# A change to a kernel

A Trainium2 kernel in Tile for eight cores. Each change is traced through the code before it is run; then its result is given, and at the end why.

## The inputs

From the reference program:

~~~python
D_MODEL = 2048
BATCH = 1
SEQ = 1024
DEPTH = 1
MIX_W = D_MODEL
ATT_W = MIX_W // 2
HEAD_DIM = 128
N_ATT_HEADS = ATT_W // HEAD_DIM
CONV_W = MIX_W // 4
CONV_TAPS = 3
POOL_W = MIX_W - ATT_W - CONV_W
POOL_WINDOWS = (2, 4, 8, 16)
POOL_GROUP = POOL_W // len(POOL_WINDOWS)
Q_BLOCK = 128
LN_EPS = 1e-5
DEEPNORM_ALPHA = (2 * DEPTH) ** 0.25
DEEPNORM_BETA = (8 * DEPTH) ** -0.25
IN_WIDTHS = (ATT_W, ATT_W, ATT_W, ATT_W, N_ATT_HEADS,
             CONV_W, CONV_W, CONV_W, CONV_W, POOL_W, POOL_W)
IN_W = sum(IN_WIDTHS)
IN_SPLITS = tuple(sum(IN_WIDTHS[:i + 1]) for i in range(len(IN_WIDTHS) - 1))
kernel_name = "hybrid_fox_shortconv_pool_deepnorm"
_drawn_inputs = setup_float32
def setup_float32(seed: int = 0) -> dict:
    key = jax.random.key(0)
    ks = jax.random.split(key, 10)
    x = jax.random.normal(ks[0], (BATCH, SEQ, D_MODEL), jnp.float32)
    w_in = jax.random.normal(ks[1], (DEPTH, D_MODEL, IN_W), jnp.float32) * D_MODEL ** -0.5
    b_f = jax.random.uniform(ks[2], (DEPTH, N_ATT_HEADS), jnp.float32, 1.0, 4.0)
    conv_w = jax.random.normal(ks[3], (DEPTH, CONV_TAPS, CONV_W), jnp.float32) * CONV_TAPS ** -0.5
    pool_w = jax.random.normal(ks[4], (DEPTH, len(POOL_WINDOWS), POOL_GROUP, POOL_GROUP),
                               jnp.float32) * POOL_GROUP ** -0.5
    pool_scale = 1.0 + 0.1 * jax.random.normal(ks[5], (DEPTH, POOL_W), jnp.float32)
    w_out = jax.random.normal(ks[6], (DEPTH, MIX_W, D_MODEL), jnp.float32) * (
        MIX_W ** -0.5 * DEEPNORM_BETA)
    ln_g = 1.0 + 0.1 * jax.random.normal(ks[7], (DEPTH, D_MODEL), jnp.float32)
    ln_b = 0.02 * jax.random.normal(ks[8], (DEPTH, D_MODEL), jnp.float32)
    return {"x": x, "w_in": w_in, "b_f": b_f, "conv_w": conv_w, "pool_w": pool_w,
            "pool_scale": pool_scale, "w_out": w_out, "ln_g": ln_g, "ln_b": ln_b}
def setup_float32(seed=0):
    import zlib
    import numpy as np
    out = dict(_drawn_inputs(seed))
    spreads = {}
    factors = {'pool_scale': 4.361, 'ln_b': 2.873}
    for name, (base, spread) in spreads.items():
        noise = np.random.default_rng([zlib.crc32(name.encode()), seed]).standard_normal(out[name].shape)
        drawn = base * np.exp(spread * noise) if base else spread * noise
        out[name] = __import__('jax').numpy.asarray(drawn.astype(out[name].dtype))
    for name, factor in factors.items():
        out[name] = (out[name] * factor).astype(out[name].dtype)
    return out
def setup_inputs():
    return {k: jnp.asarray(v).astype(jnp.bfloat16) for k, v in setup_float32(0).items()}
~~~

## The kernel

This version passes the check below.

~~~python
import numpy as np
import ml_dtypes
import concourse.bass as bass
import concourse.tile as tile
from concourse import mybir
BF = mybir.dt.bfloat16
F32 = mybir.dt.float32
ALU = mybir.AluOpType
ACTF = mybir.ActivationFunctionType
ALPHA = 2.0 ** 0.25
SCALE = 128 ** -0.5
NEG = -1.0e30
def input_shard_spec():
    return {}
def _tables():
    bf = ml_dtypes.bfloat16
    idt = np.arange(128)
    ident = np.eye(128, dtype=np.float32)
    upper = (idt[:, None] <= idt[None, :]).astype(np.float32)
    cb = np.concatenate([ident, upper, np.ones((128, 128), np.float32)], 1).astype(bf)
    mask = np.where(idt[None, :] <= idt[:, None], 0.0, NEG).astype(np.float32)
    group = (idt[:, None] % 32 == idt[None, :] % 32).astype(np.float32) * 0.25
    cf = np.concatenate([mask, group], 1).astype(np.float32)
    band = np.zeros((8, 128, 3, 128), np.float32)
    tp = idt[:, None]
    t = idt[None, :]
    for r in range(8):
        w = (2, 4, 8, 16)[r // 2]
        inw = (tp <= t) & (tp > t - w)
        band[r, :, 0] = inw / np.minimum(t + 1, w) - (tp == t)
        band[r, :, 1] = inw / float(w) - (tp == t)
        band[r, :, 2] = ((tp - 128) > t - w) / float(w)
    return cb, cf, band.reshape(8, 128, 384).astype(bf)
def kernel(tc, ins, outs):
    nc = tc.nc
    x, w_in, w_out = ins["x"], ins["w_in"], ins["w_out"]
    out = outs[0]
    cb_np, cf_np, band_np = _tables()
    cb_d = nc.inline_tensor(cb_np, name="cb_tab")
    cf_d = nc.inline_tensor(cf_np, name="cf_tab")
    band_d = nc.inline_tensor(band_np, name="band_tab")
    nc.scalar.preload_act_table_set("natural_log_exp_and_others")
    ps = nc.sync.partition_id()
    pa = nc.scalar.partition_id()
    w3 = w_in[0].rearrange("(k p) n -> p k n", p=128)
    with (
        tc.sbuf_pool(name="over", bufs=1) as ovp,
        tc.tile_pool(name="dr", bufs=1, space=bass.MemoryType.DRAM) as drp,
        tc.sbuf_pool(name="const", bufs=1) as cpool,
        tc.sbuf_pool(name="work", bufs=2) as wp,
        tc.psum_pool(name="ps", bufs=1) as pp,
    ):
        yrA = [cpool.tile([128, 8, 32], BF, name=f"yrA{p}") for p in range(4)]
        yrB = [cpool.tile([128, 8, 32], BF, name=f"yrB{p}") for p in range(4)]
        ysA = [cpool.tile([128, 8, 32], BF, name=f"ysA{p}") for p in range(4)]
        ysB = [cpool.tile([128, 8, 32], BF, name=f"ysB{p}") for p in range(4)]
        og = [drp.tile([256, 2048], BF, name=f"og{p}") for p in range(3)]
        ogs = cpool.tile([128, 8, 512], BF, name="ogs")
        xn = [cpool.tile([128, 16, 256], BF, name=f"xn{p}") for p in range(4)]
        osrc = [cpool.tile([128, 512], BF, name=f"osrc{p}") for p in range(4)]
        xs = [ovp.tile([128, 2048], BF, name=f"xs{b}", offset=b * 4096) for b in range(8)]
        wpu = ovp.tile([128, 16, 128], BF, name="wpu", offset=32768)
        wpuT = ovp.tile([128, 16, 128], BF, name="wpuT", offset=32768 + 4096)
        wo = [ovp.tile([128, 8, 2048], BF, name="wo0", offset=0), ovp.tile([128, 8, 2048], BF, name="wo1", offset=32768)]
        cb = cpool.tile([128, 384], BF, name="cb")
        cf = cpool.tile([128, 256], F32, name="cf")
        wnat = cpool.tile([128, 16, 385], BF, name="wnat")
        wq = cpool.tile([128, 16, 128], BF, name="wq")
        wk = cpool.tile([128, 16, 128], BF, name="wk")
        wc1 = cpool.tile([128, 16, 128], BF, name="wc1")
        wc2 = cpool.tile([128, 16, 128], BF, name="wc2")
        pw = cpool.tile([128, 64], BF, name="pw")
        psc = cpool.tile([128, 64], BF, name="psc")
        bf_t = cpool.tile([128, 1], BF, name="bf_t")
        band = cpool.tile([128, 384], BF, name="band")
        cw = cpool.tile([128, 3], BF, name="cw")
        xres = cpool.tile([128, 4, 512], BF, name="xres")
        gb = cpool.tile([128, 2, 512], BF, name="gb")
        ident, upper, ones = cb[:, 0:128], cb[:, 128:256], cb[:, 256:384]
        maskt, grp = cf[:, 0:128], cf[:, 128:256]
        def ldx(eng, b):
            eng.dma_start(out=xs[b][:], in_=x[0, b * 128:(b + 1) * 128, :])
        nc.scalar.dma_start(out=cb[:], in_=cb_d[:, :])
        ldx(nc.sync, 0)
        ldx(nc.scalar, 1)
        nc.sync.dma_start(out=wk[:], in_=w3[:, :, bass.ds(ps * 128 + 1024, 128)])
        ldx(nc.scalar, 2)
        ldx(nc.sync, 3)
        nc.scalar.dma_start(out=wq[:], in_=w3[:, :, bass.ds(pa * 128, 128)])
        nc.sync.dma_start(out=wpu[:], in_=w3[:, :, bass.ds((ps // 2) * 128 + 6152, 128)])
        nc.scalar.dma_start(out=pw[:], in_=ins["pool_w"][0, bass.ds(pa // 2, 1), :, bass.ds((pa % 2) * 64, 64)].rearrange("g c d -> (g c) d"))
        nc.scalar.dma_start(out=psc[:], in_=ins["pool_scale"][0:1, bass.ds(pa * 64, 64)].broadcast_to([128, 64]))
        nc.sync.dma_start(out=wnat[:, :, 0:128], in_=w3[:, :, bass.ds(ps * 128 + 2048, 128)])
        nc.sync.dma_start(out=wnat[:, :, 192:256], in_=w3[:, :, bass.ds(ps * 64 + 6664, 64)])
        nc.sync.dma_start(out=wnat[:, :, 384:385], in_=w3[:, :, bass.ds(ps + 4096, 1)])
        nc.sync.dma_start(out=bf_t[:], in_=ins["b_f"][0:1, bass.ds(ps, 1)].broadcast_to([128, 1]))
        nc.sync.dma_start(out=cf[:], in_=cf_d[:, :])
        nc.sync.dma_start(out=band[:], in_=band_d[bass.ds(ps, 1), :, :].rearrange("r p c -> (r p) c"))
        nc.sync.dma_start(out=wnat[:, :, 256:384], in_=w3[:, :, bass.ds(ps * 128 + 3072, 128)])
        nc.sync.dma_start(out=wc1[:, :, 0:64], in_=w3[:, :, bass.ds(ps * 64 + 4616, 64)])
        nc.sync.dma_start(out=wc1[:, :, 64:128], in_=w3[:, :, bass.ds(ps * 64 + 4104, 64)])
        nc.sync.dma_start(out=cw[64:128, :], in_=ins["conv_w"][0, :, bass.ds(ps * 64, 64)].rearrange("j c -> c j"))
        nc.sync.dma_start(out=wc2[:, :, 0:64], in_=w3[:, :, bass.ds(ps * 64 + 5128, 64)])
        nc.sync.dma_start(out=wc2[:, :, 64:128], in_=w3[:, :, bass.ds(ps * 64 + 5640, 64)])
        for b in range(4, 8):
            ldx(nc.sync, b)
        wo_att = w_out[0, 0:1024, :].rearrange("(r p) n -> p r n", p=128)
        wo_cv = w_out[0, 1024:1536, :].rearrange("(r p) n -> p r n", p=64)
        wo_pl = w_out[0, 1536:2048, :].rearrange("(r p) n -> p r n", p=64)
        xv = x[0].rearrange("(p ri) d -> ri p d", p=4)
        qT = cpool.tile([128, 1024], BF, name="qT")
        kT = cpool.tile([128, 1024], BF, name="kT")
        nat = cpool.tile([128, 8, 192], BF, name="nat")
        ncb = cpool.tile([128, 1024], F32, name="ncb")
        uT = cpool.tile([128, 1026], BF, name="uT")
        nc.vector.memset(uT[64:128, 0:2], 0.0)
        epst = cpool.tile([128, 1], F32, name="epst")
        nc.vector.memset(epst[:], 1e-5)
        onet = cpool.tile([128, 1], F32, name="onet")
        nc.vector.memset(onet[:], 1.0)
        cwf = cpool.tile([128, 3], F32, name="cwf")
        bfn = cpool.tile([128, 1], F32, name="bfn")
        with tc.collective(
            replica_groups=[list(range(8))],
            shared_outs=[t[:] for t in yrA + yrB + og] + [ogs[:]],
            sems=12,
        ) as cc:
            def tr(b):
                p, hb = b // 2, b % 2
                for h in range(2):
                    pt = pp.tile([128, 8, 128], BF, name=f"xtp{b}_{h}", tag="pp", bufs=3)
                    for k in range(8):
                        nc.tensor.transpose(pt[:, k, :], xs[b][:, (h * 8 + k) * 128:(h * 8 + k + 1) * 128], ident)
                    dst = xn[p][:, h * 8:(h + 1) * 8, hb * 128:(hb + 1) * 128]
                    if h == 0:
                        nc.vector.tensor_copy(dst, pt[:])
                    else:
                        nc.scalar.copy(dst, pt[:])
            def fold():
                pws = cpool.tile([128, 64], BF, name="pws")
                nc.vector.tensor_mul(pws[:], pw[:], psc[:])
                for h in range(2):
                    pt = pp.tile([128, 8, 128], BF, name=f"wpt{h}", tag="pp", bufs=3)
                    for k in range(8):
                        nc.tensor.transpose(pt[:, k, :], wpu[:, h * 8 + k, :], ident)
                    if h == 0:
                        nc.vector.tensor_copy(wpuT[:, 0:8], pt[:])
                    else:
                        nc.scalar.copy(wpuT[:, 8:16], pt[:])
                for h in range(2):
                    pw_ps = pp.tile([128, 8, 64], F32, name=f"pwps{h}", tag="pp", bufs=3)
                    for k in range(8):
                        nc.tensor.matmul(pw_ps[:, k, :], lhsT=wpuT[:, h * 8 + k, :], rhs=pws[:], start=True, stop=True)
                    if h == 0:
                        nc.vector.tensor_copy(wnat[:, h * 8:(h + 1) * 8, 128:192], pw_ps[:])
                    else:
                        nc.scalar.copy(wnat[:, h * 8:(h + 1) * 8, 128:192], pw_ps[:])
                nc.vector.tensor_copy(bfn[:], bf_t[:])
            def silu(dst, e, g, one):
                nc.scalar.activation(e, g, ACTF.Exp, scale=-1.0)
                nc.scalar.activation(e, e, ACTF.Ln, bias=one)
                nc.scalar.activation(e, e, ACTF.Exp, scale=-1.0)
                nc.vector.tensor_mul(dst, g, e)
            ncds, sgps, uhs, yps = {}, {}, {}, {}
            def nat_mm(b):
                p, hb = b // 2, b % 2
                acc = pp.tile([128, 512], F32, name=f"nat{b}", tag="pp", bufs=3)
                for k in range(16):
                    nc.tensor.matmul(acc[:, 0:385], lhsT=xn[p][:, k, hb * 128:hb * 128 + 128], rhs=wnat[:, k, :],
                                     start=(k == 0), stop=(k == 15))
                z = wp.tile([128, 1], F32, name="z")
                nc.vector.tensor_add(z[:], acc[:, 384:385], bfn[:])
                za = wp.tile([128, 1], F32, name="za")
                nc.vector.scalar_tensor_tensor(za[:], z[:], -1.0, z[:], ALU.mult, ALU.min)
                nc.scalar.activation(za[:], za[:], ACTF.Exp)
                nc.scalar.activation(za[:], za[:], ACTF.Ln, bias=onet[:])
                eg = wp.tile([128, 192], F32, name="eg")
                sgp = wp.tile([128, 192], BF, name="sgp", bufs=4)
                nc.scalar.copy(nat[:, b, :], acc[:, 0:192])
                silu(sgp[:], eg[:], acc[:, 192:384], onet[:])
                sgps[b] = sgp
                nl = wp.tile([128, 1], F32, name="nl")
                nc.vector.tensor_scalar(nl[:], z[:], -1.0, 0.0, ALU.mult, ALU.max)
                nc.vector.tensor_add(nl[:], nl[:], za[:])
                hi = wp.tile([128, 1], BF, name="hi")
                nc.vector.tensor_copy(hi[:], nl[:])
                hif = wp.tile([128, 1], F32, name="hif")
                nc.vector.tensor_copy(hif[:], hi[:])
                lo = wp.tile([128, 1], F32, name="lo")
                nc.vector.tensor_sub(lo[:], nl[:], hif[:])
                uh = wp.tile([128, 2, 128], BF, name="uh", bufs=3)
                nc.vector.tensor_scalar(uh[:, 0], upper, hif[:], None, ALU.mult)
                nc.vector.tensor_scalar(uh[:, 1], upper, lo[:], None, ALU.mult)
                uhs[b] = uh
            def nat_p0(b):
                uh = uhs[b]
                cps = pp.tile([128, 512], F32, name=f"cps{b}", tag="sm", bufs=2)
                nc.tensor.matmul(cps[:, 0:128], lhsT=ones, rhs=uh[:, 0], start=True, stop=False)
                nc.tensor.matmul(cps[:, 0:128], lhsT=ones, rhs=uh[:, 1], start=False, stop=True)
                sl = slice(b * 128, (b + 1) * 128)
                if b == 0:
                    nc.vector.tensor_copy(ncb[:, sl], cps[:, 0:128])
                else:
                    nc.vector.tensor_scalar(ncb[:, sl], cps[:, 0:128], ncb[:, b * 128 - 1:b * 128], None, ALU.add)
                ncd = wp.tile([128, 128], F32, name="ncd", bufs=4)
                nc.vector.tensor_add(ncd[:], ncb[:, sl], maskt)
                ncds[b] = ncd
                zp = pp.tile([128, 512], F32, name=f"zp{b}", tag="sm", bufs=2)
                bd = band[:, 0:128] if b == 0 else band[:, 128:256]
                nc.tensor.matmul(zp[:, 0:64], lhsT=bd, rhs=nat[:, b, 128:192], start=True, stop=(b == 0))
                if b > 0:
                    nc.tensor.matmul(zp[:, 0:64], lhsT=band[:, 256:384], rhs=nat[:, b - 1, 128:192], start=False, stop=True)
                yp = wp.tile([128, 64], BF, name="yp", bufs=3)
                nc.vector.tensor_mul(yp[:], zp[:, 0:64], sgps[b][:, 0:64])
                yps[b] = yp
            def nat_p1(b):
                p, hb = b // 2, b % 2
                ypt = pp.tile([128, 1024], BF, name=f"ypt{b}", tag="sm", bufs=2)
                nc.tensor.transpose(ypt[0:64, 0:128], yps[b][:], ident)
                nc.scalar.copy(ysB[p][0:64, hb * 4:hb * 4 + 4, :], ypt[0:64, 0:128].rearrange("c (s i) -> c s i", s=4))
            def tproj(p, w, name):
                acc = pp.tile([128, 512], F32, name=f"{name}{p}", tag="pp", bufs=3)
                for k in range(16):
                    nc.tensor.matmul(acc[:, 0:256], lhsT=w[:, k, :], rhs=xn[p][:, k, :], start=(k == 0), stop=(k == 15))
                return acc
            def pk(p):
                acc = tproj(p, wk, "k")
                nc.scalar.copy(kT[:, p * 256:(p + 1) * 256], acc[:, 0:256])
            def pq(p):
                acc = tproj(p, wq, "q")
                nc.scalar.mul(qT[:, p * 256:(p + 1) * 256], acc[:, 0:256], SCALE)
            c1s = {}
            def pc1(p):
                a1 = tproj(p, wc1, "c1")
                c1 = wp.tile([128, 256], F32, name="c1s", bufs=2)
                nc.scalar.copy(c1[:], a1[:, 0:256])
                if p == 0:
                    nc.vector.tensor_copy(cwf[64:128, :], cw[64:128, :])
                c1s[p] = c1
            def pc2(p):
                c1 = c1s[p]
                a2 = tproj(p, wc2, "c2")
                ec = wp.tile([128, 256], F32, name="ec", bufs=1)
                tg = wp.tile([128, 256], F32, name="tg", bufs=1)
                silu(tg[64:128], ec[64:128], a2[64:128, 0:256], onet[64:128])
                o = p * 256
                nc.vector.tensor_mul(uT[64:128, o + 2:o + 258], a2[0:64, 0:256], c1[0:64, :])
                nc.vector.tensor_mul(tg[64:128], tg[64:128], c1[64:128, :])
                yc = wp.tile([128, 256], F32, name="yc", bufs=1)
                nc.vector.tensor_scalar(yc[64:128], uT[64:128, o:o + 256], cwf[64:128, 0:1], None, ALU.mult)
                for j in (1, 2):
                    nc.vector.scalar_tensor_tensor(yc[64:128], uT[64:128, o + j:o + j + 256], cwf[64:128, j:j + 1], yc[64:128],
                                                   ALU.mult, ALU.add)
                nc.vector.tensor_mul(ysB[p][64:128, :, :], yc[64:128].rearrange("c (s i) -> c s i", s=8),
                                     tg[64:128].rearrange("c (s i) -> c s i", s=8))
            prs, rrs, pTs, yas = {}, {}, {}, {}
            def a1(b):
                nk = (b + 1) * 128
                s_ps = pp.tile([128, 1024], F32, name=f"s{b}", tag="s", bufs=1)
                for c0 in range(0, nk, 512):
                    c1 = min(nk, c0 + 512)
                    nc.tensor.matmul(s_ps[:, c0:c1], lhsT=qT[:, b * 128:(b + 1) * 128], rhs=kT[:, c0:c1], start=True, stop=True)
                s_sb = wp.tile([128, 1024], F32, name="ssb")
                mx = wp.tile([128, 2], F32, name="mx")
                if b > 0:
                    nc.vector.tensor_tensor_reduce(s_sb[:, 0:b * 128], s_ps[:, 0:b * 128], ncb[:, 0:b * 128], 1.0, NEG,
                                                   ALU.add, ALU.max, mx[:, 0:1])
                nc.vector.tensor_tensor_reduce(s_sb[:, b * 128:nk], s_ps[:, b * 128:nk], ncds[b][:], 1.0,
                                               mx[:, 0:1] if b > 0 else NEG, ALU.add, ALU.max, mx[:, 1:2])
                nm = wp.tile([128, 1], F32, name="nm")
                nc.vector.tensor_scalar(nm[:], mx[:, 1:2], -1.0, None, ALU.mult)
                pr = wp.tile([128, 1024], BF, name="pr")
                rs = wp.tile([128, 1], F32, name="rs")
                nc.scalar.activation(pr[:, 0:nk], s_sb[:, 0:nk], ACTF.Exp, bias=nm[:], accum_out=rs[:])
                rr = wp.tile([128, 1], F32, name="rr", bufs=3)
                nc.vector.reciprocal(rr[:], rs[:])
                prs[b], rrs[b] = pr, rr
            def a2(b):
                pr = prs[b]
                pT = wp.tile([128, 8, 128], BF, name="pT")
                t_ps = pp.tile([128, 8, 128], BF, name=f"pt{b}", tag="pt", bufs=1)
                for j in range(b + 1):
                    nc.tensor.transpose(t_ps[:, j, :], pr[:, j * 128:(j + 1) * 128], ident)
                n0 = (2 * b + 4) // 3
                nc.vector.tensor_copy(pT[:, 0:n0], t_ps[:, 0:n0])
                if n0 <= b:
                    nc.scalar.copy(pT[:, n0:b + 1], t_ps[:, n0:b + 1])
                pTs[b] = pT
            def a3(b):
                pT = pTs[b]
                yv = pp.tile([128, 512], F32, name=f"yv{b}", tag="sm", bufs=2)
                for j in range(b + 1):
                    nc.tensor.matmul(yv[:, 0:128], lhsT=pT[:, j, :], rhs=nat[:, j, 0:128], start=(j == 0), stop=(j == b))
                ya = wp.tile([128, 128], BF, name="ya")
                nc.vector.scalar_tensor_tensor(ya[:], yv[:, 0:128], rrs[b][:], sgps[b][:, 64:192], ALU.mult, ALU.mult)
                yas[b] = ya
            def a4(b):
                p, hb = b // 2, b % 2
                yat = pp.tile([128, 1024], BF, name=f"yat{b}", tag="sm", bufs=2)
                nc.tensor.transpose(yat[:, 0:128], yas[b][:], ident)
                nc.scalar.copy(ysA[p][:, hb * 4:hb * 4 + 4, :], yat[:, 0:128].rearrange("c (s i) -> c s i", s=4))
            incs = {}
            def send(dst, src, slot):
                incs[slot] = cc.remote_dma_broadcast_einops(dst[:], src[:], remote_sem=cc.sems[slot], rearrange="R p S c -> S p R c")
            def sB(p):
                send(yrB[p], ysB[p], 4 + p)
            def sA(p):
                send(yrA[p], ysA[p], p)
            accs = {}
            def opm(p, a):
                yr = (yrA, yrB)[a][p]
                slot = a * 4 + p
                cc.wait_inc(cc.sems[slot], incs[slot], acquire=[yr[:]])
                if a == 1:
                    accs[p] = pp.tile([128, 512], F32, name=f"op{p}", tag="pp", bufs=3)
                acc = accs[p]
                for r in range(8):
                    for j in range(4):
                        nc.tensor.matmul(acc[j * 32:(j + 1) * 32, :], lhsT=yr[:, r, :],
                                         rhs=wo[a][:, r, j * 512:(j + 1) * 512],
                                         start=(a == 1 and r == 0), stop=(a == 0 and r == 7), tile_position=(0, j * 32))
            def ln(p):
                acc = accs[p]
                zt = wp.tile([128, 512], F32, name="zt")
                nc.vector.scalar_tensor_tensor(zt[:], xres[:, p, :], ALPHA, acc[:], ALU.mult, ALU.add)
                st = wp.tile([128, 6], F32, name="st")
                nc.vector.bn_stats(st[:], zt[:])
                mv = wp.tile([128, 3], F32, name="mv")
                nc.vector.bn_aggr(mv[:, 0:2], st[:])
                nc.vector.tensor_mul(mv[:, 2:3], mv[:, 0:1], mv[:, 0:1])
                gp = pp.tile([128, 512], F32, name=f"gp{p}", tag="sm", bufs=2)
                nc.tensor.matmul(gp[:, 0:3], lhsT=grp, rhs=mv[:], start=True, stop=True)
                gs = wp.tile([128, 4], F32, name="gs")
                nc.vector.tensor_copy(gs[:, 0:3], gp[:, 0:3])
                nc.vector.tensor_add(gs[:, 1:2], gs[:, 1:2], gs[:, 2:3])
                nc.vector.tensor_mul(gs[:, 3:4], gs[:, 0:1], gs[:, 0:1])
                nc.vector.tensor_sub(gs[:, 1:2], gs[:, 1:2], gs[:, 3:4])
                rstd = wp.tile([128, 1], F32, name="rstd")
                nc.scalar.activation(rstd[:], gs[:, 1:2], ACTF.Ln, bias=epst[:])
                nc.scalar.activation(rstd[:], rstd[:], ACTF.Exp, scale=-0.5)
                nc.vector.scalar_tensor_tensor(zt[:], zt[:], gs[:, 0:1], gb[:, 0, :], ALU.subtract, ALU.mult)
                nc.vector.scalar_tensor_tensor(osrc[p][:], zt[:], rstd[:], gb[:, 1, :], ALU.mult, ALU.add)
                if p < 3:
                    incs[8 + p] = cc.remote_dma_broadcast_einops(og[p][:], osrc[p][:], remote_sem=cc.sems[8 + p],
                                                         repeat="R (j i) c -> S (R i) (j c)", sizes=dict(j=4))
                else:
                    incs[8 + p] = cc.remote_dma_broadcast_einops(ogs[:], osrc[p][:], remote_sem=cc.sems[8 + p],
                                                         repeat="R p c -> S p R c")
            def store(p):
                dst = og[p][:] if p < 3 else ogs[:]
                cc.wait_inc(cc.sems[8 + p], incs[8 + p], acquire=[dst])
                if p < 3:
                    nc.sync.dma_start(out=out[0, p * 256:(p + 1) * 256, :], in_=dst)
                else:
                    for j in range(4):
                        (nc.sync, nc.scalar)[j % 2].dma_start(
                            out=out[0, p * 256:(p + 1) * 256, j * 512:(j + 1) * 512].rearrange("(r i) c -> i r c", i=32),
                            in_=ogs[j * 32:(j + 1) * 32])
            def late_loads():
                for q in range(4):
                    sl = slice(q * 2, q * 2 + 2)
                    nc.sync.dma_start(out=wo[1][0:64, sl], in_=wo_pl[:, sl])
                    nc.sync.dma_start(out=wo[1][64:128, sl], in_=wo_cv[:, sl])
                for q in range(4):
                    sl = slice(q * 2, q * 2 + 2)
                    nc.sync.dma_start(out=wo[0][:, sl], in_=wo_att[:, sl])
                for j in range(4):
                    nc.sync.dma_start(out=xres[j * 32:(j + 1) * 32], in_=xv[bass.ds(ps * 32, 32), :, j * 512:(j + 1) * 512])
                    nc.sync.dma_start(out=gb[j * 32:(j + 1) * 32, 0, :], in_=ins["ln_g"][0:1, j * 512:(j + 1) * 512].broadcast_to([32, 512]))
                    nc.sync.dma_start(out=gb[j * 32:(j + 1) * 32, 1, :], in_=ins["ln_b"][0:1, j * 512:(j + 1) * 512].broadcast_to([32, 512]))
            tr(0); tr(1); pk(0); tr(2); tr(3); pk(1); pq(0); pq(1)
            fold()
            nat_mm(0); nat_mm(1); nat_p0(0); a1(0); nat_mm(2); nat_p0(1); nat_p1(0); a1(1); nat_mm(3); a2(0)
            nat_p0(2); nat_p1(1); a3(0); a2(1)
            pc1(0); a4(0); a3(1); a1(2); nat_p0(3); nat_p1(2)
            pc2(0); a4(1); sB(0); sA(0); a2(2); a1(3); nat_p1(3)
            tr(4); tr(5)
            pc1(1); a3(2); a2(3)
            tr(6); tr(7)
            late_loads()
            pc2(1); a4(2); a3(3)
            pk(2); a4(3); sB(1); sA(1)
            pq(2); nat_mm(4); nat_mm(5); nat_p0(4); a1(4)
            pc1(2); nat_p0(5); nat_p1(4); a2(4); a1(5); nat_p1(5)
            pc2(2); a3(4); a2(5)
            pk(3); a4(4); a3(5)
            pq(3); a4(5); sB(2); sA(2)
            opm(0, 1); nat_mm(6); nat_mm(7); nat_p0(6); a1(6)
            opm(0, 0); ln(0); nat_p0(7); nat_p1(6); a2(6); a1(7); nat_p1(7)
            pc1(3); a3(6); a2(7)
            pc2(3); a4(6); a3(7); sB(3)
            opm(1, 1); a4(7); sA(3)
            store(0)
            opm(1, 0); ln(1)
            opm(2, 1); opm(2, 0); ln(2)
            opm(3, 1); opm(3, 0); ln(3)
            store(1); store(2); store(3)
~~~

## The check

Each version is built for the chip and then run in the instruction-level simulator with its race detector on. The run must end, and the outputs must be finite and agree with the reference within bounds. A version can fail by a data race, a semaphore race, a deadlock, NaN or inf, wrong values, a read of memory that it has not written, or a refusal by the build. The simulator fills memory that was never written with NaN and refuses most reads of bytes that still belong to an earlier tile. Tile gives a tile its slot at its first write; tiles of one tag take their slots in the order in which the code first writes them, while other ready work may be reordered; a deadlock over slots is found when the kernel is built.

## Change 1, to the kernel above

~~~diff
--- before.py
+++ after.py
@@ -54,8 +54,8 @@
         yrB = [cpool.tile([128, 8, 32], BF, name=f"yrB{p}") for p in range(4)]
         ysA = [cpool.tile([128, 8, 32], BF, name=f"ysA{p}") for p in range(4)]
         ysB = [cpool.tile([128, 8, 32], BF, name=f"ysB{p}") for p in range(4)]
-        og = [drp.tile([256, 2048], BF, name=f"og{p}") for p in range(3)]
-        ogs = cpool.tile([128, 8, 512], BF, name="ogs")
+        og = [drp.tile([256, 2048], BF, name=f"og{p}") for p in range(2)]
+        ogs = [None, None] + [cpool.tile([128, 8, 512], BF, name=f"ogs{p}") for p in (2, 3)]
         xn = [cpool.tile([128, 16, 256], BF, name=f"xn{p}") for p in range(4)]
         osrc = [cpool.tile([128, 512], BF, name=f"osrc{p}") for p in range(4)]
         xs = [ovp.tile([128, 2048], BF, name=f"xs{b}", offset=b * 4096) for b in range(8)]
@@ -80,6 +80,8 @@
         maskt, grp = cf[:, 0:128], cf[:, 128:256]
         def ldx(eng, b):
             eng.dma_start(out=xs[b][:], in_=x[0, b * 128:(b + 1) * 128, :])
+        warm = cpool.tile([128, 512], BF, name="warm")
+        nc.vector.memset(warm[:], 0.0)
         nc.scalar.dma_start(out=cb[:], in_=cb_d[:, :])
         ldx(nc.sync, 0)
         ldx(nc.scalar, 1)
@@ -87,21 +89,21 @@
         ldx(nc.scalar, 2)
         ldx(nc.sync, 3)
         nc.scalar.dma_start(out=wq[:], in_=w3[:, :, bass.ds(pa * 128, 128)])
+        nc.sync.dma_start(out=wc1[:, :, 0:64], in_=w3[:, :, bass.ds(ps * 64 + 4616, 64)])
+        nc.sync.dma_start(out=wc1[:, :, 64:128], in_=w3[:, :, bass.ds(ps * 64 + 4104, 64)])
+        nc.sync.dma_start(out=wc2[:, :, 0:64], in_=w3[:, :, bass.ds(ps * 64 + 5128, 64)])
+        nc.sync.dma_start(out=wc2[:, :, 64:128], in_=w3[:, :, bass.ds(ps * 64 + 5640, 64)])
+        nc.sync.dma_start(out=cw[64:128, :], in_=ins["conv_w"][0, :, bass.ds(ps * 64, 64)].rearrange("j c -> c j"))
         nc.sync.dma_start(out=wpu[:], in_=w3[:, :, bass.ds((ps // 2) * 128 + 6152, 128)])
-        nc.scalar.dma_start(out=pw[:], in_=ins["pool_w"][0, bass.ds(pa // 2, 1), :, bass.ds((pa % 2) * 64, 64)].rearrange("g c d -> (g c) d"))
-        nc.scalar.dma_start(out=psc[:], in_=ins["pool_scale"][0:1, bass.ds(pa * 64, 64)].broadcast_to([128, 64]))
+        nc.sync.dma_start(out=pw[:], in_=ins["pool_w"][0, bass.ds(ps // 2, 1), :, bass.ds((ps % 2) * 64, 64)].rearrange("g c d -> (g c) d"))
+        nc.sync.dma_start(out=psc[:], in_=ins["pool_scale"][0:1, bass.ds(ps * 64, 64)].broadcast_to([128, 64]))
         nc.sync.dma_start(out=wnat[:, :, 0:128], in_=w3[:, :, bass.ds(ps * 128 + 2048, 128)])
         nc.sync.dma_start(out=wnat[:, :, 192:256], in_=w3[:, :, bass.ds(ps * 64 + 6664, 64)])
         nc.sync.dma_start(out=wnat[:, :, 384:385], in_=w3[:, :, bass.ds(ps + 4096, 1)])
+        nc.sync.dma_start(out=wnat[:, :, 256:384], in_=w3[:, :, bass.ds(ps * 128 + 3072, 128)])
         nc.sync.dma_start(out=bf_t[:], in_=ins["b_f"][0:1, bass.ds(ps, 1)].broadcast_to([128, 1]))
         nc.sync.dma_start(out=cf[:], in_=cf_d[:, :])
         nc.sync.dma_start(out=band[:], in_=band_d[bass.ds(ps, 1), :, :].rearrange("r p c -> (r p) c"))
-        nc.sync.dma_start(out=wnat[:, :, 256:384], in_=w3[:, :, bass.ds(ps * 128 + 3072, 128)])
-        nc.sync.dma_start(out=wc1[:, :, 0:64], in_=w3[:, :, bass.ds(ps * 64 + 4616, 64)])
-        nc.sync.dma_start(out=wc1[:, :, 64:128], in_=w3[:, :, bass.ds(ps * 64 + 4104, 64)])
-        nc.sync.dma_start(out=cw[64:128, :], in_=ins["conv_w"][0, :, bass.ds(ps * 64, 64)].rearrange("j c -> c j"))
-        nc.sync.dma_start(out=wc2[:, :, 0:64], in_=w3[:, :, bass.ds(ps * 64 + 5128, 64)])
-        nc.sync.dma_start(out=wc2[:, :, 64:128], in_=w3[:, :, bass.ds(ps * 64 + 5640, 64)])
         for b in range(4, 8):
             ldx(nc.sync, b)
         wo_att = w_out[0, 0:1024, :].rearrange("(r p) n -> p r n", p=128)
@@ -122,7 +124,7 @@
         bfn = cpool.tile([128, 1], F32, name="bfn")
         with tc.collective(
             replica_groups=[list(range(8))],
-            shared_outs=[t[:] for t in yrA + yrB + og] + [ogs[:]],
+            shared_outs=[t[:] for t in yrA + yrB + og + ogs[2:]],
             sems=12,
         ) as cc:
             def tr(b):
@@ -319,7 +321,8 @@
                         nc.tensor.matmul(acc[j * 32:(j + 1) * 32, :], lhsT=yr[:, r, :],
                                          rhs=wo[a][:, r, j * 512:(j + 1) * 512],
                                          start=(a == 1 and r == 0), stop=(a == 0 and r == 7), tile_position=(0, j * 32))
-            def ln(p):
+            mvs = {}
+            def lna(p):
                 acc = accs[p]
                 zt = wp.tile([128, 512], F32, name="zt")
                 nc.vector.scalar_tensor_tensor(zt[:], xres[:, p, :], ALPHA, acc[:], ALU.mult, ALU.add)
@@ -328,6 +331,9 @@
                 mv = wp.tile([128, 3], F32, name="mv")
                 nc.vector.bn_aggr(mv[:, 0:2], st[:])
                 nc.vector.tensor_mul(mv[:, 2:3], mv[:, 0:1], mv[:, 0:1])
+                mvs[p] = (zt, mv)
+            def lnb(p):
+                zt, mv = mvs[p]
                 gp = pp.tile([128, 512], F32, name=f"gp{p}", tag="sm", bufs=2)
                 nc.tensor.matmul(gp[:, 0:3], lhsT=grp, rhs=mv[:], start=True, stop=True)
                 gs = wp.tile([128, 4], F32, name="gs")
@@ -340,22 +346,22 @@
                 nc.scalar.activation(rstd[:], rstd[:], ACTF.Exp, scale=-0.5)
                 nc.vector.scalar_tensor_tensor(zt[:], zt[:], gs[:, 0:1], gb[:, 0, :], ALU.subtract, ALU.mult)
                 nc.vector.scalar_tensor_tensor(osrc[p][:], zt[:], rstd[:], gb[:, 1, :], ALU.mult, ALU.add)
-                if p < 3:
+                if p < 2:
                     incs[8 + p] = cc.remote_dma_broadcast_einops(og[p][:], osrc[p][:], remote_sem=cc.sems[8 + p],
                                                          repeat="R (j i) c -> S (R i) (j c)", sizes=dict(j=4))
                 else:
-                    incs[8 + p] = cc.remote_dma_broadcast_einops(ogs[:], osrc[p][:], remote_sem=cc.sems[8 + p],
+                    incs[8 + p] = cc.remote_dma_broadcast_einops(ogs[p][:], osrc[p][:], remote_sem=cc.sems[8 + p],
                                                          repeat="R p c -> S p R c")
             def store(p):
-                dst = og[p][:] if p < 3 else ogs[:]
+                dst = og[p][:] if p < 2 else ogs[p][:]
                 cc.wait_inc(cc.sems[8 + p], incs[8 + p], acquire=[dst])
-                if p < 3:
+                if p < 2:
                     nc.sync.dma_start(out=out[0, p * 256:(p + 1) * 256, :], in_=dst)
                 else:
                     for j in range(4):
                         (nc.sync, nc.scalar)[j % 2].dma_start(
                             out=out[0, p * 256:(p + 1) * 256, j * 512:(j + 1) * 512].rearrange("(r i) c -> i r c", i=32),
-                            in_=ogs[j * 32:(j + 1) * 32])
+                            in_=ogs[p][j * 32:(j + 1) * 32])
             def late_loads():
                 for q in range(4):
                     sl = slice(q * 2, q * 2 + 2)
@@ -368,30 +374,33 @@
                     nc.sync.dma_start(out=xres[j * 32:(j + 1) * 32], in_=xv[bass.ds(ps * 32, 32), :, j * 512:(j + 1) * 512])
                     nc.sync.dma_start(out=gb[j * 32:(j + 1) * 32, 0, :], in_=ins["ln_g"][0:1, j * 512:(j + 1) * 512].broadcast_to([32, 512]))
                     nc.sync.dma_start(out=gb[j * 32:(j + 1) * 32, 1, :], in_=ins["ln_b"][0:1, j * 512:(j + 1) * 512].broadcast_to([32, 512]))
+            wps = pp.tile([128, 512], F32, name="wps", tag="pp", bufs=3)
+            for _ in range(14):
+                nc.tensor.matmul(wps[:], lhsT=warm[:, 0:128], rhs=warm[:], start=True, stop=True)
             tr(0); tr(1); pk(0); tr(2); tr(3); pk(1); pq(0); pq(1)
+            pc1(0); pc2(0); pc1(1); pc2(1)
             fold()
             nat_mm(0); nat_mm(1); nat_p0(0); a1(0); nat_mm(2); nat_p0(1); nat_p1(0); a1(1); nat_mm(3); a2(0)
             nat_p0(2); nat_p1(1); a3(0); a2(1)
-            pc1(0); a4(0); a3(1); a1(2); nat_p0(3); nat_p1(2)
-            pc2(0); a4(1); sB(0); sA(0); a2(2); a1(3); nat_p1(3)
-            tr(4); tr(5)
-            pc1(1); a3(2); a2(3)
-            tr(6); tr(7)
+            tr(4)
+            a4(0); a3(1); a1(2); nat_p0(3); nat_p1(2); sB(0)
+            tr(5)
+            a4(1); sA(0); a2(2); a1(3); nat_p1(3); sB(1)
+            pk(2); a3(2); a2(3)
             late_loads()
-            pc2(1); a4(2); a3(3)
-            pk(2); a4(3); sB(1); sA(1)
-            pq(2); nat_mm(4); nat_mm(5); nat_p0(4); a1(4)
+            pq(2); a4(2); a3(3)
+            tr(6); a4(3); sA(1)
+            nat_mm(4); nat_mm(5); nat_p0(4); a1(4)
             pc1(2); nat_p0(5); nat_p1(4); a2(4); a1(5); nat_p1(5)
-            pc2(2); a3(4); a2(5)
+            pc2(2); a3(4); a2(5); sB(2)
+            tr(7)
             pk(3); a4(4); a3(5)
-            pq(3); a4(5); sB(2); sA(2)
+            pq(3); a4(5); sA(2)
             opm(0, 1); nat_mm(6); nat_mm(7); nat_p0(6); a1(6)
-            opm(0, 0); ln(0); nat_p0(7); nat_p1(6); a2(6); a1(7); nat_p1(7)
-            pc1(3); a3(6); a2(7)
-            pc2(3); a4(6); a3(7); sB(3)
-            opm(1, 1); a4(7); sA(3)
-            store(0)
-            opm(1, 0); ln(1)
-            opm(2, 1); opm(2, 0); ln(2)
-            opm(3, 1); opm(3, 0); ln(3)
+            opm(0, 0); nat_p0(7); nat_p1(6); a2(6); a1(7); nat_p1(7)
+            pc1(3); a3(6); lna(0); a2(7)
+            pc2(3); a4(6); sB(3)
+            opm(1, 1); a3(7); opm(1, 0); lnb(0); a4(7); sA(3); lna(1)
+            opm(2, 1); opm(2, 0); lnb(1); store(0); lna(2)
+            opm(3, 1); opm(3, 0); lnb(2); lna(3); lnb(3)
             store(1); store(2); store(3)
~~~

### Trace

1. The hunks in order.
   - `og` falls to two DRAM tiles. `ogs` becomes `[None, None]` plus SBUF tiles `ogs2` and `ogs3`.
   - `warm` [128,512] BF is added with a vector memset.
   - Loads of `wc1`, `wc2`, `cw`, `pw`, `psc` and `wnat` move on the queues.
   - `shared_outs` takes `ogs[2:]`.
   - `ln` splits into `lna` and `lnb`, with `mvs` carrying `zt` and `mv`.
   - `lnb` and `store` switch at `p < 2`; p=2 and p=3 use `ogs[p]`.
   - `wps` (tag `pp`) takes 14 matmuls.
   - The schedule moves `pc1/pc2(0,1)` earlier and `tr(6)`, `tr(7)` later than `late_loads()`.

2. The output list. `ogs` indexes are 2 and 3 only, so `None` is never sliced: `og[p]` serves 0 and 1, and `dst` in `store` follows the same test. `shared_outs` is 4+4+2+2 = 12 entries. Semaphores 8 to 11 still have one send each, with `incs[8+p]` set in `lnb(p)` before `store(p)`. For p=2 the pattern `"R p c -> S p R c"` maps [128,512] into [128,8,512], one `R` row per sender, and `in_=ogs[p][j * 32:(j + 1) * 32]` reads 32 partitions × 8 × 512. Shapes agree.

3. Warm-up. `nc.vector.memset(warm[:], 0.0)` writes all 512 columns before the matmuls read 128 and 512 of them. The output is 512 fp32, one bank. Each has start and stop, and nothing reads `wps`. PSUM stays at 3 (`pp`) + 2 (`sm`) + 2 (`s`) + 1 (`pt`) = 8 banks.

4. Moved loads. `pw` and `psc` now index with `ps` on the sync queue, which owns that value. Each destination keeps its name and slice. The four `wnat` slices plus columns 128:192 from `fold()` cover 0:385. `cw` is loaded before `pc1(0)` copies it to `cwf`. Nothing is left unwritten.

5. Are the sends still after all their writers? `sB(0)` follows `pc2(0)`, `nat_p1(0)`, `nat_p1(1)`; `sB(1)` follows `pc2(1)`, `nat_p1(2)`, `nat_p1(3)`; `sB(2)` and `sB(3)` likewise follow blocks 4,5 and 6,7. `sA(0)` follows `a4(0)` and `a4(1)`; `sA(1)` follows `a4(3)`; `sA(3)` follows `a4(7)`. Both halves are written each time.

6. Rotating tiles. `c1s` (2 slots) is taken by `pc1(0)` and `pc1(1)`, each consumed by its `pc2`. `sgp` has 4 slots: `nat_mm(4)` comes after `a3(0)`, and `nat_mm(7)` after `a3(3)`. `zt` has 2: `lna(2)` is traced after `lnb(0)`, and `lna(3)` after `lnb(1)`. In `pp`, `op0` holds one slot while `nat6` and `nat7` use two; `lna(0)` precedes `pc2(3)` and `op1`. No cycle appears.

7. The overlay. `wo[0]` spans bytes 0 to 32767, and `xs[6]`, `xs[7]` sit at 24576 to 32767. The q=3 load writes that range, and it is now traced before `tr(6)` and `tr(7)` read it. Does it destroy unread blocks? A tile gets its space at its first write, and a tile's release depends on all its accessors, `tr(7)` included. Scheduling comes after the whole trace, so the `wo[0]` loads can be held while the transposes go ahead. The transposes need nothing from `wo`, and `opm(0, 0)`, the first reader of `wo[0]`, is later than `tr(7)`. Whether fixed offsets follow this release rule is not printed; some risk stays.

8. Space: `ogs` grows by 8192 bytes per partition and `warm` adds 1024. Is there room? The fixed overlay is 65536.

9. The `const` pool, bytes per partition:
   - `yr`/`ys` 16 × 512 = 8192; `ogs` 16384; `xn` 32768; `osrc` 4096: 61440.
   - `cb` 768, `cf` 1024, `wnat` 12320: 75552.
   - `wq`, `wk`, `wc1`, `wc2` 16384: 91936.
   - `pw` and `psc` 256, `band` 768, `xres` 4096, `gb` 2048, `warm` 1024: 100128.
   - `qT` and `kT` 4096, `nat` 3072, `ncb` 4096: 111392.
   - `uT` 2052, `pws` 128: 113572.
   - `bf_t`, `cw`, `epst`, `onet`, `cwf`, `bfn`: 32 raw bytes.
   
   Raw 113604. With each tile padded to 32 bytes per partition, `uT` is 2080 and the six small ones 192: 113792.

10. The `work` pool: `eg` 1536, `sgp` 1536, `uh` 1536, `ncd` 2048, `yp` 384, `c1s` 2048, `ec`/`tg`/`yc` 3072, `ssb` 8192, `pr` 4096, `pT` 4096, `ya` 512, `zt` 4096 make 33152. Thirteen small tags with two slots and `rr` with three are 200 raw, or 26 × 32 + 96 = 928 padded: 34080.

11. Totals. Padded: 65536 + 113792 + 34080 = 213408. The Trainium skill's SBUF page gives 224 KiB active less 16 KiB of DMA-descriptor scratch, about 208 KiB, or 212992. The padded total is 416 bytes over. Raw, 212492 would leave 500. Before the change the padded sum was 213408 − 9216 = 204192, which fits and agrees with the passing version. With padding of 32 bytes per partition per tile, the new total does not fit.

12. Weighing. The space sum is met first, at build and on every schedule, though its margin is 416 bytes on a limit given as approximate. The transposes traced after `late_loads()` come second: held loads would close that question, while a plain program-order reading would let `tr(6)` meet weights. Sends, slots and semaphores close. The forecast is a refusal by the build for lack of SBUF space.

Verdict before the run: the build refuses it (chance of passing: 30 in 100).

### Result

The version was refused by the build.

~~~text
ValueError: Not enough space for pool "work" with 33.28125 kb per partition, max_allocated=0 in MemoryType.SB. There was 32.71875 kb per partition left
Pool allocated at kernel.py:60
~~~

## Trying a fix

Step 11 found it. The message's 33.28125 kb is step 10's 34080 bytes; 32.71875 kb, or 33504, remained, so 576 are missing. Moving the 1024-byte `warm` from `const` into `ovp` at 40960, behind `wpuT` and inside `wo[1]`, keeps the warm-up and both `ogs` tiles.

~~~diff
--- before.py
+++ after.py
@@ -81,5 +81,5 @@
         def ldx(eng, b):
             eng.dma_start(out=xs[b][:], in_=x[0, b * 128:(b + 1) * 128, :])
-        warm = cpool.tile([128, 512], BF, name="warm")
+        warm = ovp.tile([128, 512], BF, name="warm", offset=40960)
         nc.vector.memset(warm[:], 0.0)
         nc.scalar.dma_start(out=cb[:], in_=cb_d[:, :])
~~~

The space left for `work` becomes 33.71875 kb against 33.28125 kb, 448 bytes to spare, and `ovp` stays at 65536 bytes. `wo[1]` is first written after `warm` and waits for its last matmul. The refusal may have hidden another fault: `tr(6)` and `tr(7)` read `xs` blocks after the code of the overlapping `wo[0]` loads. Those loads should wait for these reads too, so passing is likelier than not. Chance of passing: 68 in 100.

The patched version passed the check.

The run confirms that the pools now fit and that no second fault shows, with `tr(6)` and `tr(7)` still traced after `late_loads()`; the patched version was not run on a chip. The patch cures the shortage and keeps every part of the change. It adds one order: the first write of `wo[1]` waits for the last warm-up matmul. Halving `warm` would free only 512 bytes, too few.

## Why change 1 failed

The rule that decides is that all SBUF pools open at the same time must together fit one partition; it comes from the build's message, and the Trainium skill's SBUF page gives about 208 KiB as usable. Before the change `const` was 9216 bytes smaller, the second `ogs` tile's 8192 and `warm`'s 1024, so 42720 bytes were left for the same `work` pool.

On a chip. The build refuses this version, so no program exists and nothing reaches a chip.

The trace in hindsight. Step 11 decided it, with the pool sums of steps 9 and 10.

The 416 bytes of steps 11 and 12 are reckoned against 212992, a limit that the trace calls approximate; against the build's own limit the excess is 576 bytes. With 65536 + 113792 placed, the capacity comes to 212832, which is 160 below the 212992 taken as limit; the printed lines do not say where the 160 bytes go.

Step 7 left a doubt over `tr(6)` and `tr(7)` after `late_loads()`. Of overlapping tiles placed by offset, a later tile's first write waits for the last use of the tiles written earlier on its bytes, so the `wo[0]` loads wait for those transposes. The patched version keeps that order and passes.

To carry over. When a change adds persistent SBUF tiles to a nearly full kernel, add up every SBUF pool open at the same time in padded bytes per partition, counting slots, and treat the roughly 208 KiB as an upper figure. A short-lived tile in an overlay gap that a later tile already spans adds nothing to that sum.
